# A change to a kernel

A Trainium2 kernel in Tile. Each change is traced through the code before it is run; then its result is given, and at the end why.

## The inputs

From the reference program:

~~~python
D_MODEL = 1024
BATCH = 1
SEQ = 256
DEPTH = 2
N_MEM = 256
XA_HEADS = 4
XA_HEAD_DIM = D_MODEL // XA_HEADS
HEAD_DIM = 64
DIL_GROUPS = ((128, 1), (512, 4), (2048, 16))
N_DIL = len(DIL_GROUPS)
HEADS_PER_GROUP = 8
ATT_WIDTH = N_DIL * HEADS_PER_GROUP * HEAD_DIM
ATT_OUT = HEADS_PER_GROUP * HEAD_DIM
SSD_EXPAND = 2
SSD_INNER = SSD_EXPAND * D_MODEL
SSD_HEAD_DIM = 64
SSD_HEADS = SSD_INNER // SSD_HEAD_DIM
SSD_STATE = 128
SSD_GROUPS = 8
SSD_CONV = 4
SSD_CHUNK = 128
SSD_CONV_CH = SSD_INNER + 2 * SSD_GROUPS * SSD_STATE
N_BRANCH = 2
IN_WIDTH = 3 * ATT_WIDTH + SSD_INNER + SSD_CONV_CH + SSD_HEADS + N_BRANCH * D_MODEL
D_FF = 2816
N_SUBNORMS = 8
EPS = 1e-6
kernel_name = "hybrid_dilated_attn_ssd_macaron_trunk"
_drawn_inputs = setup_inputs
def setup_inputs(seed: int = 0) -> dict:
    key = jax.random.key(seed)
    ks = jax.random.split(key, 32)
    f32 = jnp.float32
    def nrm(k, shape, fan_in):
        return jax.random.normal(k, shape, f32) * (fan_in ** -0.5)
    dt0 = jnp.exp(jax.random.uniform(ks[10], (DEPTH, SSD_HEADS), f32, math.log(1e-3), math.log(1e-1)))
    return {
        "x": jax.random.normal(ks[0], (BATCH, SEQ, D_MODEL), f32),
        "mem": jax.random.normal(ks[1], (BATCH, N_MEM, D_MODEL), f32),
        "norm_g": 1.0 + 0.02 * jax.random.normal(ks[2], (DEPTH, N_SUBNORMS, D_MODEL), f32),
        "ffn1_gate": nrm(ks[3], (DEPTH, D_MODEL, D_FF), D_MODEL),
        "ffn1_up": nrm(ks[4], (DEPTH, D_MODEL, D_FF), D_MODEL),
        "ffn1_down": nrm(ks[5], (DEPTH, D_FF, D_MODEL), D_FF),
        "w_in": nrm(ks[6], (DEPTH, D_MODEL, IN_WIDTH), D_MODEL),
        "b_gate": 0.01 * jax.random.normal(ks[7], (DEPTH, N_BRANCH * D_MODEL), f32),
        "conv_w": nrm(ks[8], (DEPTH, SSD_CONV, SSD_CONV_CH), SSD_CONV),
        "conv_b": 0.01 * jax.random.normal(ks[9], (DEPTH, SSD_CONV_CH), f32),
        "dt_bias": dt0 + jnp.log(-jnp.expm1(-dt0)),
        "a_log": jnp.log(jax.random.uniform(ks[11], (DEPTH, SSD_HEADS), f32, 1.0, 16.0)),
        "d_skip": 1.0 + 0.02 * jax.random.normal(ks[12], (DEPTH, SSD_HEADS), f32),
        "ssd_norm_g": 1.0 + 0.02 * jax.random.normal(ks[13], (DEPTH, SSD_INNER), f32),
        "w_att_out": nrm(ks[14], (DEPTH, ATT_OUT, D_MODEL), ATT_OUT),
        "w_ssd_out": nrm(ks[15], (DEPTH, SSD_INNER, D_MODEL), SSD_INNER),
        "w_o": nrm(ks[16], (DEPTH, D_MODEL, D_MODEL), D_MODEL),
        "mem_norm_g": 1.0 + 0.02 * jax.random.normal(ks[17], (DEPTH, D_MODEL), f32),
        "xa_wq": nrm(ks[18], (DEPTH, D_MODEL, XA_HEADS * XA_HEAD_DIM), D_MODEL),
        "xa_wk": nrm(ks[19], (DEPTH, D_MODEL, XA_HEADS * XA_HEAD_DIM), D_MODEL),
        "xa_wv": nrm(ks[20], (DEPTH, D_MODEL, XA_HEADS * XA_HEAD_DIM), D_MODEL),
        "xa_wo": nrm(ks[21], (DEPTH, XA_HEADS * XA_HEAD_DIM, D_MODEL), XA_HEADS * XA_HEAD_DIM),
        "ffn2_gate": nrm(ks[22], (DEPTH, D_MODEL, D_FF), D_MODEL),
        "ffn2_up": nrm(ks[23], (DEPTH, D_MODEL, D_FF), D_MODEL),
        "ffn2_down": nrm(ks[24], (DEPTH, D_FF, D_MODEL), D_FF),
    }
def setup_inputs(seed=0):
    import zlib
    import numpy as np
    out = dict(_drawn_inputs(seed))
    spreads = {}
    factors = {'b_gate': 8.0, 'conv_b': 4.211, 'd_skip': 5.26, 'ssd_norm_g': 3.176}
    for name, (base, spread) in spreads.items():
        noise = np.random.default_rng([zlib.crc32(name.encode()), seed]).standard_normal(out[name].shape)
        drawn = base * np.exp(spread * noise) if base else spread * noise
        out[name] = __import__('jax').numpy.asarray(drawn.astype(out[name].dtype))
    for name, factor in factors.items():
        out[name] = (out[name] * factor).astype(out[name].dtype)
    return out
~~~

## The kernel

This version passes the check below. Parts that the changes do not touch are left out, as marked.

~~~python
import math
from contextlib import ExitStack
import concourse.bass as bass
import concourse.tile as tile
from concourse import mybir
from concourse._compat import with_exitstack
F32 = mybir.dt.float32
F32R = mybir.dt.float32r
I32 = mybir.dt.int32
AF = mybir.ActivationFunctionType
ALU = mybir.AluOpType
AX = mybir.AxisListType
DEPTH = 2
D = 1024
S = 256
KB = D // 128
FF_UNITS = 2816 // 256
GROUPS = 8
EPS = 1e-6
BIG = 1e30
RAW = 3
NBUF = 5
NT2 = 28
NT1 = 4
SPLIT = 4
FF_TOK = 2
MARGIN = 300
AHEAD = 700
SLACK = 180
LAT_A = 60
LAT_V = 120
LAT_B = 60
URGENT = 14
def ffn_plan(name, l):
    p = [(name + m, l, i) for m in ("_gate", "_up") for i in range(FF_TOK)]
    for j in range(FF_TOK, FF_UNITS):
        p += [(name + "_gate", l, j), (name + "_up", l, j)]
        if j == FF_TOK:
            p += [(name + "_down", l, i) for i in range(FF_TOK - 1)]
        if FF_TOK <= j <= FF_UNITS - SPLIT:
            p.append((name + "_down", l, j - 1))
    return p + [(name + "_down", l, FF_UNITS - SPLIT + i) for i in range(SPLIT)]
def plan():
    p = []
    for l in range(DEPTH):
        p += ffn_plan("ffn1", l)
        p += [("dtv", l, 0), ("dtv", l, 1)] + [("vw", l, i) for i in (0, 1)]
        p += [("q", l, 2 * g) for g in range(3)] + [("k", l, 2 * g) for g in range(3)]
        p += [("v", l, 0), ("vw", l, 2), ("vw", l, 3)]
        p += [("q", l, 2 * g + 1) for g in range(3)] + [("k", l, 2 * g + 1) for g in range(3)]
        p += [("gate0", l, u) for u in range(4)] + [("gate1", l, u) for u in range(2)]
        for g in range(GROUPS):
            p.append(("bc", l, g))
# ... lines 54 to 68 left out
PLAN = plan()
WIDE = ("vw", "gate0", "gate1", "z", "xa_wv")
def wide(name, i):
    return name in WIDE or name.endswith(("_gate", "_up")) and i < FF_TOK
@with_exitstack
def tile_trunk(ctx: ExitStack, tc: tile.TileContext, x, mem, gains, hparams, chparams, b_gate, wts, out):
    nc = tc.nc
    pool = lambda name, bufs, **kw: ctx.enter_context(tc.tile_pool(name=name, bufs=bufs, **kw))
    const = pool("const", 1)
    prm = pool("prm", 1)
    wp = pool("wp", 1)
# ... lines 80 to 82 left out
    t2p = pool("t2p", NT2)
# ... lines 84 to 89 left out
    def t2(name, shape=(128, 2, 256), dt=F32):
        return t2p.tile(list(shape), dt, name=name, tag="t2")
    def t1(name, shape=(128, 256), dt=F32):
        return t1p.tile(list(shape), dt, name=name, tag="t1")
    def bt(name, shape, dt=F32):
        return btp.tile(list(shape), dt, name=name, tag=f"bt{shape[1]}")
    def small(name, shape, bufs=2):
        return sm.tile(list(shape), F32, name=name, tag=name, bufs=bufs)
    clk = {"PE": 0.0, "DVE": 0.0, "ACT": 0.0, "POOL": 0.0, "DMA": 0.0, "SP": 0.0}
    avail = {}
    last_read = {}
    bank_use = {}
    patterns = {}
    def cells(ap):
        dims = tuple(tuple(d) for d in ap.ap)
        off = ap.offset % dims[0][0] if dims[0][0] else ap.offset
        key = (off, dims[1:])
        if key not in patterns:
            at = {off}
            for step, n in dims[1:]:
                at = {a + step * i for a in at for i in range(n if step else 1)}
            patterns[key] = frozenset(a // 64 for a in at)
        name = ap.tensor.name
        return [(name, c) for c in patterns[key]]
    size = lambda ap: math.prod(d[1] for d in list(ap.ap)[1:])
    scalars = lambda ins: sum(size(i) == 1 for i in ins[1:])
    in_psum = lambda ap: ap.tensor.name in tag_of
    def pe_cost(op, out, ins, k):
        m, n = size(ins[0]), size(ins[1])
        if op == "transpose":
            return 109
        if ins[0].dtype == F32R:
            return n / 2.4 + 13.4
        return 2 * max(112, 2 * n / 2.4 + (28 if m == 64 else 3))
    table = ["Exp"]
    TABLES = {AF.Silu: "Silu", AF.Exp: "Exp", AF.Tanh: "Exp", AF.Ln: "Ln"}
    def act_cost(op, out, ins, k):
        f = k["func"]
        t = 0
        if f in TABLES and TABLES[f] != table[0]:
            table[0] = TABLES[f]
            t = 1280
        n = 0.836 * size(out) + (50 if in_psum(ins[0]) else 93)
        return t + n + 93 * ("accum_out" in k) + 93 * scalars(ins)
    def dve_cost(op, out, ins, k):
        per = 6.2 if op == "reciprocal" else 0.52 if op == "tensor_scalar" and not in_psum(ins[0]) else 1.04
        return 70 + per * size(ins[0]) + 60 * scalars(ins)
    def pool_cost(op, out, ins, k):
        return 300 + (165 if k.get("op") == ALU.pow else 3.5) * size(out)
    def dma_cost(op, out, ins, k):
        return 4 * 128 * size(out) / 360
    now = lambda: clk["PE"]
    class Engine:
        def __init__(self, name, eng, cost, lat, ahead, slack):
            self.fetch = 1100 if name == "DMA" else 0
            self.name, self.eng, self.cost, self.lat, self.ahead, self.slack = name, eng, cost, lat, ahead, slack
        def io(self, a, k):
            outs = [k["out"]] if "out" in k else [a[0]]
            if "accum_out" in k:
                outs.append(k["accum_out"])
            ins = [v for v in a[0 if "out" in k else 1:] if isinstance(v, bass.AP)]
            ins += [v for n, v in k.items() if n not in ("out", "accum_out") and isinstance(v, bass.AP)]
            return outs, ins
        def at(self, ins):
            t = max((avail.get(c, 0) for ap in ins for c in cells(ap)), default=0)
            return max([t] + [self.bank(ap) for ap in ins])
        def bank(self, ap):
            who, end = bank_use.get(ap.tensor.name, (self.name, 0))
            return 0 if who == self.name else end + LAT_B
        def ok(self, *a, **k):
            outs, ins = self.io(a, k)
            c = now() if self.name == "DMA" else clk[self.name]
            return c <= now() + self.ahead and self.at(ins) <= max(c, now()) + self.slack
        def do(self, what, *a, **k):
            outs, ins = self.io(a, k)
            if self.name == "ACT":
                k2 = dict(k, func=a[2])
            else:
                k2 = k
            start = max(clk[self.name], self.at(ins), self.bank(outs[0]), now() + self.fetch)
            end = start + self.cost(what, outs[0], ins, k2)
            clk[self.name] = end
            for o in outs:
                for c in cells(o):
                    avail[c] = end + self.lat
            for ap in outs + ins:
                if in_psum(ap):
                    bank_use[ap.tensor.name] = (self.name, end)
            for i in ins:
                last_read[i.tensor.name] = max(last_read.get(i.tensor.name, 0), end)
            return getattr(self.eng, what)(*a, **k)
        def __call__(self, what, *a, **k):
            while not self.ok(*a, **k):
                yield
            self.do(what, *a, **k)
    PE = Engine("PE", nc.tensor, pe_cost, 100, 0, -MARGIN)
    ACT = Engine("ACT", nc.scalar, act_cost, LAT_A, AHEAD, SLACK)
    DVE = Engine("DVE", nc.vector, dve_cost, LAT_V, AHEAD, SLACK)
    POOL = Engine("POOL", nc.gpsimd, pool_cost, 60, AHEAD, SLACK)
    DMA = Engine("DMA", nc.sync, dma_cost, 900, 1e9, 0)
    slots = {"ps": [0.0] * 2, "un": [0.0] * 2, "acc": [0.0] * 4}
    tag_of = {}
    def has(tag, n=1):
        return sum(t <= now() for t in slots[tag]) >= n
    def bank(tag, name, shape):
        assert slots[tag], tag
        slots[tag].remove(min(slots[tag]))
        p = (accp if tag == "acc" else psum).tile(list(shape), F32, name=name, tag=tag)
        tag_of[p.tensor.name] = tag
        return p
    def give(p):
        slots[tag_of[p.tensor.name]].append(last_read[p.tensor.name] + 100)
    def ps(name, shape=(128, 2, 256)):
        return bank("ps", name, shape)
    def un(name, shape=(128, 2, 256)):
        while not has("un"):
            idle()
        return bank("un", name, shape)
    def acc_tile(name):
        return bank("acc", name, (128, 512))
    tasks = []
    def spawn(gen):
        tasks.append(gen)
        return gen
    def tick():
        if 8 * (st["dve"] - 2 * st["got"]) + max(0, 16 - st["pos"]) < URGENT:
            feed()
        for t in list(tasks):
            try:
                next(t)
            except StopIteration:
                tasks.remove(t)
        feed()
    stuck = [0]
    def idle():
        t = now()
        tick()
        if now() == t:
            clk["PE"] += 50
            stuck[0] += 1
            if stuck[0] > 2000:
                raise RuntimeError(f"the schedule is stuck: {[t.__name__ for t in tasks]}")
        else:
            stuck[0] = 0
    def until(t):
        while t in tasks:
            idle()
    h = [const.tile([128, D], F32, name=f"h{t}") for t in range(2)]
    for c in (slice(0, 512), slice(512, 1024)):
        DMA.do("dma_start", h[0][:, c], x[:128, c])
    def gain(ap):
        g = gp.tile([128, D], F32, name="gain")
        DMA.do("dma_start", g, ap.partition_broadcast(128))
        return g
    first_gain = gain(gains[0, 0])
    ii = sm.tile([128, 128], I32, name="ii", bufs=1)
    nc.gpsimd.iota(ii, pattern=[[1, 128]], base=0, channel_multiplier=-1)
    ident = const.tile([128, 128], F32, name="ident")
    nc.vector.tensor_scalar(ident, ii, 0.0, None, op0=ALU.is_equal)
    causal = const.tile([128, 128], F32, name="causal")
    nc.vector.tensor_scalar(causal, ii, 0.0, None, op0=ALU.is_ge)
    after = const.tile([128, 128], F32, name="after")
    nc.vector.tensor_scalar(after, ii, 0.0, None, op0=ALU.is_lt)
    nhalf = const.tile([128, 1], F32, name="nhalf")
# ... lines 254 to 259 left out
    def half(i):
        u, a = divmod(i, 2)
        n = 1152 if PLAN[u][0] == "dtv" else 2048
        return u, a, n, slice(a * n // 2, (a + 1) * n // 2)
    def feed():
# ... lines 265 to 275 left out
        while st["act"] < st["dma"] and st["act"] // 2 < st["freed"] + NBUF:
# ... lines 277 to 279 left out
            if a == 0:
                units[u] = (wp.tile([128, 2048], F32R, name="wh", bufs=NBUF),
                            wp.tile([128, 2048], F32R, name="wl", bufs=NBUF))
# ... lines 283 to 286 left out
        while st["dma"] < total and raw_free and raw_free[0] <= now():
            raw_free.pop(0)
            u, a, n, s = half(st["dma"])
            raw = wp.tile([128, 1024], F32, name="raw", bufs=RAW)[:, :n // 2]
            DMA.do("dma_start", raw, wts[u][:, s])
            raws[st["dma"]] = raw
            st["dma"] += 1
    def get(name, l, i):
        u = st["got"]
        assert PLAN[u] == (name, l, i), (PLAN[u], name, l, i)
        st["got"] += 1
        st["pos"] = 0
        while u not in units:
            assert u < st["freed"] + NBUF, "weights"
            idle()
        wh, wl = units[u]
        k, n = dict(dtv=(4, 1152)).get(name, (2 if name in ROWS else 4 if wide(name, i) else KB, 2048))
        v = lambda w: w[:, :n].rearrange("p (k c) -> p k c", k=k)
        return v(wh), v(wl), u
    def drop(w):
        order_freed.add(w[2])
        while st["freed"] in order_freed:
            order_freed.remove(st["freed"])
            st["freed"] += 1
    def wait(*aps, tag="ps", n=1):
        while not has(tag, n) or PE.at(aps) + MARGIN > now():
            yield
    def split(hi, lo, src):
        yield from ACT("activation", hi, src, AF.Copy)
        yield from DVE("tensor_sub", lo, src, hi.bitcast(F32))
    def mm1(o, a, b, start, stop):
        if not start and o.ap[-1][1] == 512:
            tick()
        while PE.at((a, b)) > now():
            idle()
        PE.do("matmul", o, a, b, start=start, stop=stop)
    def mm3(o, a, b, start, stop):
        tick()
        st["pos"] += 1
        mm1(o, a[0], b[0], start, False)
        mm1(o, a[0], b[1], False, False)
        mm1(o, a[1], b[0], False, stop)
    def mm3t(o, a, b, start, stop):
        yield from PE("matmul", o, a[0], b[0], start=start, stop=False)
        yield from PE("matmul", o, a[0], b[1], start=False, stop=False)
        yield from PE("matmul", o, a[1], b[0], start=False, stop=stop)
    both = lambda p, *ix: (p[0][ix], p[1][ix])
    al = slice(None)
    tok = lambda t: slice(t * 128, (t + 1) * 128)
    blk = tok
    blk2 = lambda u: slice(u * 256, (u + 1) * 256)
    def xk(xx, k, cols):
        tiles = xx[k // 2]
        return tiles[0][:, k % 2, cols], tiles[1][:, k % 2, cols]
    def wide_pass(o, ws, xx, t):
        for i, w in enumerate(ws):
            tok_major(o, w, xx, t, 4 * i, 4)
# ... lines 344 to 356 left out
    def feat_major(o, w, xx):
        for f in range(2):
            for k in range(KB):
                mm3(o[:, f], both(w, al, k, blk(f)), xk(xx, k, al), k == 0, k == KB - 1)
        drop(w)
    def tok_major(o, w, xx, t, k0=0, kn=KB):
        for k in range(k0, k0 + kn):
            mm3(o, xk(xx, k, tok(t)), both(w, al, k - k0, al), k == 0, k == KB - 1)
    def row_mm(acc, w, xx, t, first, last, mid=None):
        for hf in range(2):
            for k in range(2):
                mm3(acc[t][hf], (xx[0][:, k, tok(t)], xx[1][:, k, tok(t)]), both(w, al, k, HV[hf]),
                    first and k == 0, last and k == 1)
            if hf == 0 and mid:
                mid()
    def accs():
        while not has("acc", 4):
            idle()
        return [[acc_tile("acc") for _ in range(2)] for _ in range(2)]
    def split_tiles(name, n=4):
        return [(t2(name + "h", dt=F32R), t2(name + "l", dt=F32R)) for _ in range(n)]
    def x_tiles():
        xx = [tuple(xtp.tile([128, 2, 256], F32R, name="xT" + c, tag="xT") for c in "hl") for _ in range(4)]
        for p in xx:
            for a in p:
                avail.update((c, math.inf) for c in cells(a))
        return xx
    HV = [slice(0, 512), slice(512, 1024)]
    halves = lambda a: lambda hf: a[:, HV[hf]]
    def squares(src, hf, ms):
        junk = t2("junk", (128, 512))
        yield from ACT("activation", junk, src(hf), AF.Square, scale=1.0 / 32, accum_out=ms[:, hf:hf + 1])
    def root(ms):
        r = small("r", [128, 1], 4)
        yield from POOL("tensor_scalar", r, ms[:, 0:1], ms[:, 1:2], EPS, op0=ALU.add, op1=ALU.add)
        yield from POOL("tensor_tensor", r, r, nhalf, op=ALU.pow)
        return r
    def normed(xx, src, r, g, t):
# ... lines 395 to 399 left out
        for hf, xn in enumerate(xs):
            yield from wait(xn)
            p = ps("xT", (128, 2, 2, 128))
            for i in range(4):
# ... lines 404 to 408 left out
    def prenorm(xx, src, g, t):
        ms = small("ms", [128, 2], 6)
        for hf in range(2):
            yield from squares(src, hf, ms)
        r = yield from root(ms)
        yield from normed(xx, src, r, g, t)
    def boundary(post, half, pre, xx):
        gs = [gain(post), gain(pre) if xx is not None else None]
# ... lines 417 to 457 left out
    def row_units(name, l, n, src, chain):
        acc = accs()
        for i in range(n - SPLIT):
            xx = src(i)
            w = get(name, l, i)
            for t in range(2):
                row_mm(acc, w, xx, t, i == 0, False)
            drop(w)
        m = n - SPLIT
        return row_finish(acc, lambda i: get(name, l, m + i), lambda i: src(m + i), SPLIT, m == 0, chain)
    def ffn(name, l, xx, ready, make_chain, early=lambda: None):
        hts = {}
        def act(j, g, u):
            s = t2("silu")
            yield from ACT("activation", s, g, AF.Silu)
            give(g)
            yield from DVE("tensor_mul", s, s, u)
            give(u)
            yield from split(*hts[j], s)
        def gate_tok(res, p):
            s = t2("hm0", (128, 512))
            yield from ACT("activation", s, p, AF.Silu)
            give(p)
            res.append(s)
        def act_tok(res, t, p):
# ... lines 483 to 486 left out
            give(p)
            yield from wait(s)
            pt = ps("hT", (128, 2, 2, 128))
            for i in range(4):
# ... lines 491 to 494 left out
        def new_h(j):
            hts[j] = (t2("hth", dt=F32R), t2("htl", dt=F32R))
# ... lines 497 to 514 left out
        acc = None
        def down(j):
            until(pend[0])
            until(pend[j])
            w = get(name + "_down", l, j)
            for t in range(2):
                row_mm(acc, w, hts[j], t, j == 0, False)
            drop(w)
# ... lines 523 to 541 left out
        def hidden(i):
            until(pend[m + i])
            return hts[m + i]
        return row_finish(acc, lambda i: get(name + "_down", l, m + i), hidden, SPLIT, False, chain)
    masks = []
    def make_masks():
        for qt in range(2):
            nk = 128 * (qt + 1)
            m = const.tile([128, 3, nk], F32, name=f"mask{qt}")
            it = t2p.tile([128, nk], I32, name="diff", tag="t2")
# ... lines 552 to 557 left out
            for gi, d in ((1, 4), (2, 16)):
                mod = t2p.tile([128, nk], I32, name="mod", tag="t2")
# ... lines 560 to 563 left out
    def load_params(l):
        chp = prm.tile([128, 192], F32, name="chp", bufs=1)
        DMA.do("dma_start", chp, chparams[l])
        hp = prm.tile([128, 3, 32], F32, name="hp", bufs=1)
        DMA.do("dma_start", hp, hparams[l].partition_broadcast(128))
        return chp, hp
    def mix(l, xx, ready, params, kv):
# ... lines 571 to 578 left out
        acsD = dram.tile([32, 256], F32, name="acsD")
        def decays(dt_raw):
# ... lines 581 to 601 left out
            for t in range(2):
                yield from DVE("scalar_tensor_tensor", r4(a[:, t]), dt[:, :, t], -1.0, r4(na), op0=ALU.mult, op1=ALU.mult)
            yield from wait(a)
            pa = ps("pa", (128, 512))
            for t in range(2):
                yield from PE("matmul", pa[:, t * 32:t * 32 + 32], causal, a[:, t], start=True, stop=True)
            yield from PE("matmul", pa[:, 64:96], after, a[:, 0], start=True, stop=True)
            for t in range(2):
                yield from PE("matmul", pa[:32, 128 + t * 128:256 + t * 128], a[:, t], causal, start=True, stop=True)
            yield from DVE("tensor_scalar", nacs.rearrange("p t h -> p (t h)"), pa[:, :64], -1.0, None, op0=ALU.mult)
            yield from ACT("activation", ea.rearrange("p t h -> p (t h)"), pa[:, 32:96], AF.Exp)
            acsT = small("acsT", [32, 256], 1)
            yield from DVE("tensor_copy", acsT, pa[:32, 128:384])
            give(pa)
            yield from DMA("dma_start", acsD, acsT)
            while DMA.at((acsD,)) > now():
                yield
        vt = [None] * 6
        def evac_v(i, t, p, a):
            if vt[i] is None:
                vt[i] = t2("v")
            if t is None:
                yield from ACT("activation", vt[i], p, AF.Copy)
            else:
                yield from ACT("activation", vt[i][:, t], p[:, a:a + 256], AF.Copy)
            give(p)
        dt_raw = small("dt_raw", [128, 2, 32], 1)
        def evac_dt(t, p):
            yield from DVE("tensor_copy", dt_raw[:, t], p[:, :32])
            yield from evac_v(0, t, p, 32)
        def evac_vw(a, t, p):
            for h_ in range(2):
                if vt[a + 2 * h_] is None:
                    vt[a + 2 * h_] = t2("v")
                yield from ACT("activation", vt[a + 2 * h_][:, t], p[:, blk2(h_)], AF.Copy)
            give(p)
        wd = {}
        for t in range(2):
            p = un("dtv", (128, 512))
            for i in range(2):
                if t == 0:
                    wd[i] = get("dtv", l, i)
                tok_major(p[:, :288], wd[i], xx, t, 4 * i, 4)
                if t == 1:
                    drop(wd[i])
            spawn(evac_dt(t, p))
            p = un("v1", (128, 512))
            for i in range(2):
                if t == 0:
                    wd[2 + i] = get("vw", l, i)
                tok_major(p, wd[2 + i], xx, t, 4 * i, 4)
                if t == 1:
                    drop(wd[2 + i])
            spawn(evac_vw(2, t, p))
        decay_task = spawn(decays(dt_raw))
        def late_v():
            w = get("v", l, 0)
            p = un("v")
            for t in range(2):
                tok_major(p[:, t], w, xx, t)
            drop(w)
            spawn(evac_v(1, None, p, 0))
            wide_units("vw", l, 1, xx, lambda t, p: spawn(evac_vw(3, t, p)))
        qs, ks = [None] * 6, [None] * 6
        def evac_qk(dst, i, p, scale):
            dst[i] = t2("qk")
            yield from ACT("activation", dst[i], p, AF.Copy, scale=scale)
            give(p)
        def qk(o):
            for name, dst, sc in (("q", qs, -0.125), ("k", ks, 1.0)):
                for g in range(3):
                    p = un(name)
                    feat_major(p, get(name, l, 2 * g + o), xx)
                    last = spawn(evac_qk(dst, 2 * g + o, p, sc))
            return last
        att = [None, None]
        p_free = [4]
        def head(i, hh, po, prev):
            hb = slice((hh % 2) * 64, (hh % 2) * 64 + 64)
            P = []
            while p_free[0] < 2:
                yield
            p_free[0] -= 2
            for qt in range(2):
                nk = 128 * (qt + 1)
                per = 512 // nk if nk == 256 else 3
                pt = bt("P", (128, 3 * nk))
                mn, msk = 3e38, masks[qt].rearrange("p g k -> p (g k)")
                for g0 in range(0, 3, per):
                    gs = range(g0, min(3, g0 + per))
                    yield from wait(*[t[i // 2 + 2 * g] for g in gs for t in (qs, ks)], tag="acc")
                    sc = acc_tile("sc")
                    for g in gs:
                        yield from PE("matmul", sc[:, (g - g0) * nk:(g - g0 + 1) * nk], qs[2 * g + i // 2][hb, i % 2, tok(qt)],
                                         ks[2 * g + i // 2][hb, i % 2, :nk], start=True, stop=True)
                    part = slice(g0 * nk, (g0 + len(gs)) * nk)
                    low = small("mn", [128, 1], 8)
                    yield from DVE("tensor_tensor_reduce", out=pt[:, part], in0=sc[:, :len(gs) * nk], in1=msk[:, part],
                                                   scale=1.0, scalar=mn, op0=ALU.add, op1=ALU.min, accum_out=low)
                    mn = low
                    give(sc)
                P.append((pt, mn))
            dens = []
            for pt, mn in P:
                den = small("den", [128, 1], 4)
                yield from ACT("activation", pt, pt, AF.Exp, scale=-1.0, bias=mn, accum_out=den)
                dens.append(den)
            for (pt, mn), den in zip(P, dens):
                yield from DVE("reciprocal", den, den)
                yield from DVE("tensor_scalar", pt, pt, den, None, op0=ALU.mult)
            while prev is not None and prev in tasks:
                yield
            if po[0] is None:
                while not has("ps"):
                    yield
                po[0] = ps("o", (128, 256))
            P0, P1 = P[0][0], P[1][0]
            for g in range(3):
                yield from wait(P0, P1)
                pp = ps("pT", (128, 512))
                yield from PE("transpose", pp[:, 0:128], P0[:, blk(g)], ident)
                yield from PE("transpose", pp[:, 128:256], P1[:, g * 256:g * 256 + 128], ident)
                yield from PE("transpose", pp[:, 256:384], P1[:, g * 256 + 128:g * 256 + 256], ident)
                pT = t2("pT", (128, 384))
                if g == 1:
                    yield from DVE("tensor_copy", pT, pp[:, :384])
                else:
                    yield from ACT("activation", pT, pp[:, :384], AF.Copy)
                give(pp)
                vv = vt[2 * g + hh // 4]
                vs = slice((hh % 4) * 64, (hh % 4) * 64 + 64)
                yield from PE("matmul", po[0][hb, :256], vv[:, 0, vs], pT[:, :256], start=g == 0, stop=False)
                yield from PE("matmul", po[0][hb, 128:256], vv[:, 1, vs], pT[:, 256:384], start=False, stop=g == 2)
                if g == 2:
                    p_free[0] += 2
            if hh % 2 == 1:
                yield from split(att[i // 2][0][:, i % 2], att[i // 2][1][:, i % 2], po[0])
                give(po[0])
        def attention(after_q):
            prev = None
            for i in range(4):
                if i % 2 == 0:
                    while after_q[i // 2] is None or after_q[i // 2] in tasks:
                        yield
                    att[i // 2] = split_tiles("att", 1)[0]
                po = [None]
                for hh in (2 * i, 2 * i + 1):
                    prev = spawn(head(i, hh, po, prev))
            while prev in tasks:
                yield
        after_q = [None, None]
        att_task = spawn(attention(after_q))
        after_q[0] = qk(0)
        late_v()
        after_q[1] = qk(1)
        def gate_bias(which):
            bg = gp.tile([128, D], F32, name="gain")
            DMA.do("dma_start", bg, b_gate[l, which].partition_broadcast(128))
            return bg
        def gate_act(p, bg, b, t, res):
            g = t2("gate", (128, 512))
            yield from DVE("tensor_tensor", g, p, bg[:, HV[b]], op=ALU.add)
            give(p)
            yield from ACT("activation", g, g, AF.Tanh, scale=0.5)
            res[t][b] = g
        def gate_block(which, bg, b, res):
            wide_units(f"gate{which}", l, b, xx, lambda t, p: spawn(gate_act(p, bg, b, t, res)))
        m0, g1 = [[None] * 2, [None] * 2], [[None] * 2, [None] * 2]
        bg = gate_bias(0)
# ... lines 771 to 774 left out
        def conv(p, b0, step, res):
            xr, o = t2("raw_xbc"), t2("conv")
            yield from ACT("activation", xr, p, AF.Copy)
            give(p)
            for f in range(2):
                b = b0 + f * step
                yield from DVE("tensor_scalar", o[:, f], xr[:, f], cw[:, b, 3:4], cb[:, b:b + 1], op0=ALU.mult, op1=ALU.add)
            for k in (2, 1, 0):
                for f in range(2):
                    b = b0 + f * step
                    sh = 3 - k
                    yield from DVE("scalar_tensor_tensor", o[:, f, sh:], xr[:, f, :S - sh], cw[:, b, k:k + 1], o[:, f, sh:],
                                                   op0=ALU.mult, op1=ALU.add)
            yield from ACT("activation", o, o, AF.Silu)
            res.append(o)
        def z_gate(p, res):
            zt = t2("zt")
            yield from ACT("activation", zt, p.rearrange("p (g c) -> p g c", g=2), AF.Silu)
            give(p)
            res.append(zt)
        def decay_block(g, W, cbm, rxs, rz):
            h4 = slice(4 * g, 4 * g + 4)
            while decay_task in tasks:
                yield
            for c in range(2):
                ab = t2("ab", (128, 4, 128))
                yield from DMA("dma_start", ab, acsD[h4, tok(c)].partition_broadcast(128))
                W.append(ab)
            for c in range(2):
                for r in range(4):
                    yield from POOL("tensor_scalar", W[c][:, r], W[c][:, r], nacs[:, c, 4 * g + r:4 * g + r + 1], 0.0,
                                 op0=ALU.add, op1=ALU.min)
            while len(rz) < 2 or not rxs:
                yield
            for c in range(2):
                yield from ACT("activation", W[c], W[c], AF.Exp)
            while not cbm:
                yield
            for c in range(2):
                yield from DVE("tensor_tensor", W[c], W[c], cbm[0][:, c][:, None, :].to_broadcast([128, 4, 128]), op=ALU.mult)
        def ssd(g, rBC, rxs, rz, yy):
            h4 = slice(4 * g, 4 * g + 4)
            heads4 = lambda a: a.rearrange("p (r d) -> p r d", d=64)
            wide = lambda a: a[:, :, None].to_broadcast([128, 4, 64])
            W, cbs = [], []
            decay = spawn(decay_block(g, W, cbs, rxs, rz))
            while not rBC:
                yield
            BC = rBC[0]
            yield from wait(BC)
            pc = ps("cb", (128, 512))
            for c in range(2):
# ... lines 827 to 837 left out
            xs = rxs[0]
            yield from wait(xs)
            px = ps("xsT")
            for c in range(2):
# ... lines 842 to 853 left out
            while decay in tasks:
                yield
            yield from wait(xdd, *W, n=2)
            po, py = ps("yoff"), ps("y")
            yield from PE("matmul", po[:, 0], bT, xdd, start=True, stop=True)
# ... lines 859 to 873 left out
            for c in range(2):
                yield from DVE("tensor_tensor", y[:, c], y[:, c], rz[c][:, g % 2], op=ALU.mult)
            ms = small("gms", [128, 2], 2)
            for c in range(2):
                junk = t1("junk")
                yield from ACT("activation", junk, y[:, c], AF.Square, scale=1.0 / 16, accum_out=ms[:, c:c + 1])
            r = small("gr", [128, 2], 2)
            yield from POOL("tensor_scalar", ms, ms, EPS, None, op0=ALU.add)
            yield from POOL("tensor_tensor", r, ms, nhalf.to_broadcast([128, 2]), op=ALU.pow)
            for c in range(2):
                yield from ACT("activation", y[:, c], y[:, c], AF.Copy, scale=r[:, c:c + 1])
            yield from wait(y)
            pT = ps("yT")
            for f in range(2):
                for c in range(2):
                    yield from PE("transpose", pT[:, f, tok(c)], y[:, c, blk(f)], ident)
            yh, yl = t2("yh", dt=F32R), t2("yl", dt=F32R)
            for f in range(2):
                yield from ACT("activation", yh[:, f], pT[:, f], AF.Copy, scale=sg[:, 2 * g + f:2 * g + f + 1])
            for f in range(2):
                yield from DVE("scalar_tensor_tensor", yl[:, f], pT[:, f], sg[:, 2 * g + f:2 * g + f + 1],
                             yh[:, f].bitcast(F32), op0=ALU.mult, op1=ALU.subtract)
            give(pT)
            yy.extend((yh, yl))
        def group_units(g):
            if g % 2 == 0:
                rzs.append([])
            rBC, rxs, rz, yy = [], [], rzs[-1], []
            task = spawn(ssd(g, rBC, rxs, rz, yy))
            p = un("BC")
            feat_major(p, get("bc", l, g), xx)
            spawn(conv(p, 16 + g, GROUPS, rBC))
            if g >= 2:
                ssd_out(g - 2)
            p = un("xs")
            feat_major(p, get("xs", l, g), xx)
            spawn(conv(p, 2 * g, 1, rxs))
            if g == 1:
                attend()
            if g % 2 == 0:
                wide_units("z", l, g // 2, xx, lambda t, p: spawn(z_gate(p, rz)))
            return task, yy
        ssd_acc = []
        def ssd_out(g):
            until(groups[g][0])
            if not ssd_acc:
                ssd_acc.extend(accs())
            w = get("ssd_out", l, g)
            for t in range(2):
                row_mm(ssd_acc, w, groups[g][1], t, g == 0, False)
            drop(w)
        def merge0(acc):
            for b in range(2):
                for t in range(2):
                    yield from DVE("scalar_tensor_tensor", m0[t][b], m0[t][b], 1.0, acc[t][b], op0=ALU.add, op1=ALU.mult)
                    give(acc[t][b])
        def attend():
            until(att_task)
            acc = accs()
            for i in range(2):
                w = get("att_out", l, i)
                for t in range(2):
                    row_mm(acc, w, att[i], t, i == 0, i == 1)
                drop(w)
            spawn(merge0(acc))
        groups, rzs = [], []
        for g in range(GROUPS):
            groups.append(group_units(g))
            if g == 3:
                gate_block(1, bg, 1, g1)
            if g == 4:
                kv["norm"]()
        ssd_out(6)
        acc = ssd_acc
        for u in range(3):
            kv["key"](u)
        mm = split_tiles("m")
        def merge(t):
            for b in range(2):
                m = t2("m", (128, 512))
                yield from DVE("scalar_tensor_tensor", m, g1[t][b], 1.0, acc[t][b], op0=ALU.add, op1=ALU.mult)
                give(acc[t][b])
                yield from DVE("tensor_tensor", m, m, m0[t][b], op=ALU.add)
                yield from wait(m)
                p = ps("mT", (128, 2, 2, 128))
                for i in range(4):
                    yield from PE("transpose", p[:, i // 2, i % 2], m[:, blk(i)], ident)
                for i in range(2):
                    hi, lo = mm[2 * b + i]
                    yield from ACT("activation", hi[:, :, tok(t)], p[:, i], AF.Copy, scale=0.5)
                    yield from DVE("scalar_tensor_tensor", lo[:, :, tok(t)], p[:, i], 0.5, hi[:, :, tok(t)].bitcast(F32),
                                                   op0=ALU.mult, op1=ALU.subtract)
                give(p)
        until(groups[7][0])
        w = get("ssd_out", l, 7)
        ms = []
        for t in range(2):
            row_mm(acc, w, groups[7][1], t, False, True)
            ms.append(spawn(merge(t)))
        drop(w)
        kv["key"](3)
# ... lines 975 to 978 left out
    def xattn(l, xx, K, V):
        qh = []
        def evac_q(p):
            hi, lo = t2("xqh", dt=F32R), t2("xql", dt=F32R)
            yield from ACT("activation", hi, p, AF.Copy, scale=-1.0 / 16)
            yield from DVE("scalar_tensor_tensor", lo, p, -1.0 / 16, hi.bitcast(F32), op0=ALU.mult, op1=ALU.subtract)
            give(p)
            qh.append((hi, lo))
        O = [None] * 4
        def head(hd, ev):
            while ev in tasks:
                yield
            yield from wait(*qh[hd])
            sc = ps("xs")
            for qt in range(2):
                for k in range(2):
                    yield from mm3t(sc[:, qt], both(qh[hd], al, k, tok(qt)), both(K[hd], al, k, al), k == 0, k == 1)
            mn = small("xmn", [128, 2], 2)
            yield from DVE("tensor_reduce", out=mn, in_=sc, op=ALU.min, axis=AX.X)
            P = t2("xP")
            den = small("xden", [128, 2], 2)
            for qt in range(2):
                yield from ACT("activation", P[:, qt], sc[:, qt], AF.Exp, scale=-1.0, bias=mn[:, qt:qt + 1],
                                     accum_out=den[:, qt:qt + 1])
            give(sc)
            yield from DVE("reciprocal", den, den)
            for qt in range(2):
                yield from DVE("tensor_scalar", P[:, qt], P[:, qt], den[:, qt:qt + 1], None, op0=ALU.mult)
            yield from wait(P)
            pT = ps("xpT")
            for mt in range(2):
                for qt in range(2):
                    yield from PE("transpose", pT[:, mt, tok(qt)], P[:, qt, blk(mt)], ident)
            ph, pl = t2("ph", dt=F32R), t2("pl", dt=F32R)
            yield from split(ph, pl, pT)
            give(pT)
            while not has("ps") or None in V[hd // 2]:
                yield
            o = ps("xo")
            for f in range(2):
                for mt in range(2):
                    yield from mm3t(o[:, f], both(V[hd // 2][mt], al, blk(2 * (hd % 2) + f)), (ph[:, mt], pl[:, mt]), mt == 0, mt == 1)
            oh, ol = t2("oh", dt=F32R), t2("ol", dt=F32R)
            yield from split(oh, ol, o)
            give(o)
            O[hd] = (oh, ol)
# ... lines 1025 to 1039 left out
        def early():
            if l == 0:
                spawn(make_masks())
            par.append(load_params(l))
        ready = ffn("ffn1", l, xx, ready, lambda: boundary(gains[l, 1], True, gains[l, 2], xu), early)
        K, V, mx = [], {}, []
        def norm_mem():
            g = gain(gains[l, 8])
            mx.extend(split_tiles("mem"))
            for t in range(2):
                m = [t2("mem", (128, 512)) for _ in range(2)]
                for hf in range(2):
                    DMA.do("dma_start", m[hf], mem[t * 128:(t + 1) * 128, HV[hf]])
                yield from prenorm(mx, lambda hf: m[hf], g, t)
        def start_norm():
            kv["task"] = spawn(norm_mem())
        def evac_kv(dst, p):
            hl = (t2("kvh", dt=F32R), t2("kvl", dt=F32R))
            yield from split(*hl, p)
            give(p)
            dst.append(hl)
        def key(hd):
            until(kv["task"])
            p = un("xk")
            feat_major(p, get("xa_wk", l, hd), mx)
            spawn(evac_kv(K, p))
        def evac_v(b, t, p):
            hl = (t2("kvh", (128, 512), F32R), t2("kvl", (128, 512), F32R))
            yield from split(*hl, p)
            give(p)
            V[b][t] = hl
        def value(b):
            V[b] = [None, None]
            wide_units("xa_wv", l, b, mx, lambda t, p: spawn(evac_v(b, t, p)))
# ... lines 1074 to 1081 left out
        def attended(i):
            until(heads[i])
            return O[i]
# ... lines 1085 to 1090 left out
ROWS = ("ffn1_down", "ffn2_down", "att_out", "ssd_out", "w_o", "xa_wo")
def _pack(inputs):
    import numpy as np
    A = {k: np.asarray(v) for k, v in inputs.items()}
    def cols(w):
        f = w.shape[1]
        return w.reshape(8, 128, f // 256, 256).transpose(2, 1, 0, 3).reshape(f // 256, 128, 2048)
    def wide_cols(w):
        b = w.shape[1] // 512
        return w.reshape(2, 4, 128, b, 512).transpose(3, 0, 2, 1, 4).reshape(2 * b, 128, 2048)
    def rows(w):
        k = w.shape[0]
        return w.reshape(k // 256, 2, 128, 1024).transpose(0, 2, 1, 3).reshape(k // 256, 128, 2048)
    chs, packs = [], {}
    for l in range(DEPTH):
# ... lines 1106 to 1114 left out
        B, C = xbc[:, 2048:3072], xbc[:, 3072:]
# ... lines 1116 to 1118 left out
        part = lambda i: v[:, 256 * i:256 * i + 256]
# ... lines 1120 to 1133 left out
        part = lambda a: a.reshape(a.shape[0] // 128, 128, -1).transpose(1, 0, 2).reshape(128, -1)
# ... lines 1135 to 1144 left out
_ORDER = ["x", "mem", "gains", "hparams", "chparams", "b_gate", "wts"]
def kernel(**inputs):
# ... lines 1147 to 1152 left out
    for name in _ORDER:
        a = np.ascontiguousarray(packed[name])
        arrays[f"in_{name}"] = a
        args.append(nc.dram_tensor(f"in_{name}", a.shape, mybir.dt.from_np(a.dtype), kind="ExternalInput").ap())
    args.append(nc.dram_tensor("out_h", (S, D), F32, kind="ExternalOutput").ap())
# ... lines 1158 to 1162 left out
~~~

## The check

Each version is built for the chip and then run in the instruction-level simulator with its race detector on. The run must end, and the outputs must be finite and agree with the reference within bounds. A version can fail by a data race, a semaphore race, a deadlock, NaN or inf, wrong values, a read of memory that it has not written, or a refusal by the build. The simulator fills memory that was never written with NaN and refuses most reads of bytes that still belong to an earlier tile. Tile gives a tile its slot at its first write; tiles of one tag take their slots in the order in which the code first writes them, while other ready work may be reordered; a deadlock over slots is found when the kernel is built.

## Change 1, to the kernel above

~~~diff
--- before.py
+++ after.py
@@ -27,8 +27,9 @@
 MARGIN = 300
 AHEAD = 700
 SLACK = 180
-LAT_A = 60
+LAT_A = 130
 LAT_V = 120
+LAT_P = 200
 LAT_B = 60
 URGENT = 14
 def ffn_plan(name, l):
@@ -120,7 +121,9 @@
             return 109
         if ins[0].dtype == F32R:
             return n / 2.4 + 13.4
-        return 2 * max(112, 2 * n / 2.4 + (28 if m == 64 else 3))
+        if m == 64 or out.ap[0][1] == 64 or list(ins[0].ap)[0][1] == 64:
+            return 2 * n / 2.4 + 15
+        return 2 * max(112, 2 * n / 2.4 + 3)
     table = ["Exp"]
     TABLES = {AF.Silu: "Silu", AF.Exp: "Exp", AF.Tanh: "Exp", AF.Ln: "Ln"}
     def act_cost(op, out, ins, k):
@@ -135,7 +138,9 @@
         per = 6.2 if op == "reciprocal" else 0.52 if op == "tensor_scalar" and not in_psum(ins[0]) else 1.04
         return 70 + per * size(ins[0]) + 60 * scalars(ins)
     def pool_cost(op, out, ins, k):
-        return 300 + (165 if k.get("op") == ALU.pow else 3.5) * size(out)
+        if k.get("op") == ALU.pow:
+            return 580 * size(out)
+        return max(475 + 70 * min(size(out) - 1, 2), 300 + 3.5 * size(out))
     def dma_cost(op, out, ins, k):
         return 4 * 128 * size(out) / 360
     now = lambda: clk["PE"]
@@ -182,11 +187,11 @@
             while not self.ok(*a, **k):
                 yield
             self.do(what, *a, **k)
-    PE = Engine("PE", nc.tensor, pe_cost, 100, 0, -MARGIN)
+    PE = Engine("PE", nc.tensor, pe_cost, LAT_P, 0, -MARGIN)
     ACT = Engine("ACT", nc.scalar, act_cost, LAT_A, AHEAD, SLACK)
     DVE = Engine("DVE", nc.vector, dve_cost, LAT_V, AHEAD, SLACK)
     POOL = Engine("POOL", nc.gpsimd, pool_cost, 60, AHEAD, SLACK)
-    DMA = Engine("DMA", nc.sync, dma_cost, 900, 1e9, 0)
+    DMA = Engine("DMA", nc.sync, dma_cost, 1900, 1e9, 0)
     slots = {"ps": [0.0] * 2, "un": [0.0] * 2, "acc": [0.0] * 4}
     tag_of = {}
     def has(tag, n=1):
@@ -676,67 +681,80 @@
             return last
         att = [None, None]
         p_free = [4]
-        def head(i, hh, po, prev):
-            hb = slice((hh % 2) * 64, (hh % 2) * 64 + 64)
-            P = []
-            while p_free[0] < 2:
-                yield
-            p_free[0] -= 2
+        def pair(i, prev):
+            hbs = (slice(0, 64), slice(64, 128))
+            Ps, mns = [[], []], [[], []]
+            while p_free[0] < 4:
+                yield
+            p_free[0] -= 4
             for qt in range(2):
                 nk = 128 * (qt + 1)
                 per = 512 // nk if nk == 256 else 3
-                pt = bt("P", (128, 3 * nk))
-                mn, msk = 3e38, masks[qt].rearrange("p g k -> p (g k)")
+                msk = masks[qt].rearrange("p g k -> p (g k)")
+                mn = [3e38, 3e38]
+                for x in range(2):
+                    Ps[x].append(bt("P", (128, 3 * nk)))
                 for g0 in range(0, 3, per):
                     gs = range(g0, min(3, g0 + per))
-                    yield from wait(*[t[i // 2 + 2 * g] for g in gs for t in (qs, ks)], tag="acc")
-                    sc = acc_tile("sc")
+                    yield from wait(*[t[i // 2 + 2 * g] for g in gs for t in (qs, ks)], tag="acc", n=2)
+                    scs = [acc_tile("sc") for _ in range(2)]
                     for g in gs:
-                        yield from PE("matmul", sc[:, (g - g0) * nk:(g - g0 + 1) * nk], qs[2 * g + i // 2][hb, i % 2, tok(qt)],
-                                         ks[2 * g + i // 2][hb, i % 2, :nk], start=True, stop=True)
+                        for x in range(2):
+                            yield from PE("matmul", scs[x][:, (g - g0) * nk:(g - g0 + 1) * nk],
+                                          qs[2 * g + i // 2][hbs[x], i % 2, tok(qt)],
+                                          ks[2 * g + i // 2][hbs[x], i % 2, :nk], start=True, stop=True)
                     part = slice(g0 * nk, (g0 + len(gs)) * nk)
-                    low = small("mn", [128, 1], 8)
-                    yield from DVE("tensor_tensor_reduce", out=pt[:, part], in0=sc[:, :len(gs) * nk], in1=msk[:, part],
-                                                   scale=1.0, scalar=mn, op0=ALU.add, op1=ALU.min, accum_out=low)
-                    mn = low
-                    give(sc)
-                P.append((pt, mn))
-            dens = []
-            for pt, mn in P:
-                den = small("den", [128, 1], 4)
-                yield from ACT("activation", pt, pt, AF.Exp, scale=-1.0, bias=mn, accum_out=den)
-                dens.append(den)
-            for (pt, mn), den in zip(P, dens):
-                yield from DVE("reciprocal", den, den)
-                yield from DVE("tensor_scalar", pt, pt, den, None, op0=ALU.mult)
+                    for x in range(2):
+                        low = small("mn", [128, 1], 8)
+                        yield from DVE("tensor_tensor_reduce", out=Ps[x][qt][:, part], in0=scs[x][:, :len(gs) * nk],
+                                       in1=msk[:, part], scale=1.0, scalar=mn[x], op0=ALU.add, op1=ALU.min,
+                                       accum_out=low)
+                        mn[x] = low
+                        give(scs[x])
+                for x in range(2):
+                    mns[x].append(mn[x])
+            for x in range(2):
+                dens = []
+                for pt, mn in zip(Ps[x], mns[x]):
+                    den = small("den", [128, 1], 4)
+                    yield from ACT("activation", pt, pt, AF.Exp, scale=-1.0, bias=mn, accum_out=den)
+                    dens.append(den)
+                for pt, den in zip(Ps[x], dens):
+                    yield from DVE("reciprocal", den, den)
+                    yield from DVE("tensor_scalar", pt, pt, den, None, op0=ALU.mult)
             while prev is not None and prev in tasks:
                 yield
-            if po[0] is None:
-                while not has("ps"):
-                    yield
-                po[0] = ps("o", (128, 256))
-            P0, P1 = P[0][0], P[1][0]
+            while not has("acc"):
+                yield
+            po = acc_tile("o")
             for g in range(3):
-                yield from wait(P0, P1)
-                pp = ps("pT", (128, 512))
-                yield from PE("transpose", pp[:, 0:128], P0[:, blk(g)], ident)
-                yield from PE("transpose", pp[:, 128:256], P1[:, g * 256:g * 256 + 128], ident)
-                yield from PE("transpose", pp[:, 256:384], P1[:, g * 256 + 128:g * 256 + 256], ident)
-                pT = t2("pT", (128, 384))
-                if g == 1:
-                    yield from DVE("tensor_copy", pT, pp[:, :384])
-                else:
-                    yield from ACT("activation", pT, pp[:, :384], AF.Copy)
-                give(pp)
-                vv = vt[2 * g + hh // 4]
-                vs = slice((hh % 4) * 64, (hh % 4) * 64 + 64)
-                yield from PE("matmul", po[0][hb, :256], vv[:, 0, vs], pT[:, :256], start=g == 0, stop=False)
-                yield from PE("matmul", po[0][hb, 128:256], vv[:, 1, vs], pT[:, 256:384], start=False, stop=g == 2)
+                yield from wait(*Ps[0], *Ps[1], n=2)
+                pps, pTs = [ps("pT", (128, 512)) for _ in range(2)], []
+                for x in range(2):
+                    P0, P1 = Ps[x]
+                    yield from PE("transpose", pps[x][:, 0:128], P0[:, blk(g)], ident)
+                    yield from PE("transpose", pps[x][:, 128:256], P1[:, g * 256:g * 256 + 128], ident)
+                    yield from PE("transpose", pps[x][:, 256:384], P1[:, g * 256 + 128:g * 256 + 256], ident)
                 if g == 2:
-                    p_free[0] += 2
-            if hh % 2 == 1:
-                yield from split(att[i // 2][0][:, i % 2], att[i // 2][1][:, i % 2], po[0])
-                give(po[0])
+                    p_free[0] += 4
+                for x in range(2):
+                    pT = t2("pT", (128, 384))
+                    if g == 1:
+                        yield from DVE("tensor_copy", pT, pps[x][:, :384])
+                    else:
+                        yield from ACT("activation", pT, pps[x][:, :384], AF.Copy)
+                    give(pps[x])
+                    pTs.append(pT)
+                yield from wait(*pTs, n=0)
+                vv = vt[2 * g + i // 2]
+                for kt, qq in ((0, slice(0, 256)), (1, slice(128, 256))):
+                    for x in range(2):
+                        hh = 2 * i + x
+                        vs = slice((hh % 4) * 64, (hh % 4) * 64 + 64)
+                        yield from PE("matmul", po[hbs[x], qq], vv[:, kt, vs], pTs[x][:, :256] if kt == 0 else pTs[x][:, 256:384],
+                                      start=g == 0 and kt == 0, stop=g == 2 and kt == 1)
+            yield from split(att[i // 2][0][:, i % 2], att[i // 2][1][:, i % 2], po[:, :256])
+            give(po)
         def attention(after_q):
             prev = None
             for i in range(4):
@@ -744,9 +762,7 @@
                     while after_q[i // 2] is None or after_q[i // 2] in tasks:
                         yield
                     att[i // 2] = split_tiles("att", 1)[0]
-                po = [None]
-                for hh in (2 * i, 2 * i + 1):
-                    prev = spawn(head(i, hh, po, prev))
+                prev = spawn(pair(i, prev))
             while prev in tasks:
                 yield
         after_q = [None, None]
~~~

### Trace

1. The hunks in order.
 - Constants: `LAT_A` 60 to 130, new `LAT_P = 200`. These are Python model numbers.
 - `pe_cost`: a new branch reads `out.ap[0][1]` and the partition count of `ins[0]`.
 - `pool_cost`: new formulas.
 - `PE` latency becomes `LAT_P`, and `DMA` latency becomes 1900.
 - `head` becomes `pair`: two heads in one generator. It touches tags `acc` (scores and now `o`), `ps` (two `pT`), `bt384`, `bt768`, `mn`, `den` and `t2`, plus `p_free`, the matmul order and the start/stop flags.
 - `attention` spawns one `pair` per i and no longer builds `po`.

2. Do the model edits reach an instruction operand? `clk`, `avail`, `slots` and `last_read` only decide when a generator emits its next call. Tile still derives the semaphores from the emitted accesses. `out.ap[0][1]` is safe, since `mm1` already indexes `o.ap[-1][1]`. `LAT_P` is defined at module level before `PE` is built. A transpose returns 109 before the new branch. So the edits change trace order only, and that matters where slots are scarce (step 8).

3. Scores. Slots `acc` = 4 banks, and each `acc_tile` is (128,512) F32 = 2048 bytes = one bank.
 - For qt=0, nk=128 and per=3: one trip, g=0,1,2, columns 0:128, 128:256, 256:384.
 - For qt=1, nk=256 and per=2: trips g0=0 (columns 0:256, 256:512) and g0=2 (0:256).
 - `wait(..., tag="acc", n=2)` is followed at once by two `acc_tile` calls with no yield between, so another task cannot take the second.
 - Row tiles: x=0 contracts partitions 0-63 and x=1 contracts 64-127. Can two row tiles write one bank together, which the Trainium skill's PSUM page calls a collision? `scs[x][:, ...]` gives each x its own tile and bank. Every write to `scs[0]` comes from rows 0-63, and every write to `scs[1]` from rows 64-127. That closes it.
 - Each score matmul has `start=True`. A later one in the bank clears bits but not data, and nothing accumulates there.

4. Minimum chain and `P` tiles.
 - `mn = [3e38, 3e38]` restarts for each qt. Trip one uses the float, trip two the previous `low` of the same x. `mns[x]` ends as [qt0, qt1].
 - `mn` tiles per pair: 2 for qt0 plus 4 for qt1 = 6, within bufs=8. The later `for pt, mn in zip(...)` rebinds the list name `mn`, but no line uses the list afterwards.
 - `den`: 4 per pair, bufs=4, each last used in its own `tensor_scalar`.
 - `bt384`: Ps[0][0] and Ps[1][0]. `bt768`: Ps[0][1] and Ps[1][1]. That is two live of each. The old code with `p_free = [4]` let two heads hold one of each tag, so the peak per tag is equal. The buffer count itself stands in omitted lines.
 - `part` writes 0:384 for qt0, and 0:512 then 512:768 for qt1. All columns are written before `Exp` reads the tile whole.

5. `p_free`. Pair 0 takes 4, so pair 1 yields at `while p_free[0] < 4`. Pair 0 adds 4 at g==2, after its last transposes have been emitted, and these are the last readers of the P tiles. Pair 1 stands ahead of pair 2 in `tasks`, so it gets the count first. Could pair 2 overtake and then wait on `prev` for ever? `tick` walks `list(tasks)` in spawn order, so pair 1 always tests first. No cycle there.

6. Output bank `po`.
 - `while not has("acc")`, then `po = acc_tile("o")`. Pair i holds one `acc`, and pair i+1 needs 2 of the other 3. Pair i+1 allocates its own `po` only once `prev` has left `tasks`.
 - `po` is first written at g=0, before `p_free` rises at g=2. The next pair's `sc` tiles therefore follow it in first-write order.
 - Other `acc` users: `attend` runs `until(att_task)` before `accs()`, and the first `ssd_out` is at g=2, after that. No one holding acc waits for attention.
 - Accumulation order at g=0: kt0/x0 start, columns 0:256, partitions 0-63; kt0/x1 start, partitions 64-127; then kt1/x0 without start on 128:256; then kt1/x1. Does the second start wipe x0's bits? The Trainium skill's PSUM page gives the clear as the bank times the quadrants written. x0 is quadrants 0-1 and x1 is 2-3, so x0's bits stay set and kt1 adds. At g=1 and g=2 no start occurs.
 - These are two column tiles with K=128 in one bank, a case the same page permits. Both start at legal partitions, 0 and 64.
 - `split(..., po[:, :256])` reads columns 0:256 on all 128 partitions, all written. The ACT and DVE operands are [128,256], with one PSUM input for `tensor_sub`. `give(po)` follows a read, so `last_read` has the name.

7. Transposes and `ps`.
 - `wait(*Ps[0], *Ps[1], n=2)`, then both `ps` at once. Each `pps[x]` gets columns 0:128, 128:256 and 256:384, and the copy reads :384. The pair holds no `ps` while waiting for two, since `po` moved to `acc`. `ssd` likewise asks for `n=2` before taking `po, py`.
 - `wait(*pTs, n=0)`: `has("ps", 0)` is always true, so only readiness counts.
 - Index check: the old `vt[2*g+hh//4]` with hh=2i+x equals `vt[2*g+i//2]`. `vs` uses (hh % 4)*64: i=1,x=1 gives 192:256; i=3,x=1 has hh=7 and gives 192:256 too. The halves of pT are :256 (keys block 0, both query blocks) and 256:384 (keys block 1, query block 1), landing in 0:256 and 128:256. Correct.
 - Who writes `vt[1],[3],[5]` before pair 2? `late_v` precedes `qk(1)`, whose six `un` tiles can be obtained only after the two `un` banks of the V evacuations are given back. Those writes are traced earlier.

8. Tag `t2`, 28 slots. The long-lived tiles are vt 6, q/k 12, att up to 4, m0 4 and g1 2. The sum of 28 is not reached together, because the first six q/k end with pair 1. The new need is two `pT` live before either is read, where the old loop needed one. Pairs also overlap scores with the previous values only after `p_free` rises at g=2, so attention may run later against the gates and group 0.
 - With only pair 3 unfinished: vt 3 + q/k 6 + att 4 + m0 4 + g1 2 = 19. Two z tiles and yh/yl make 23, and two `pT` make 25. Group 1's `raw_xbc`, `conv` and `ab` tiles come on top if its tasks run before attention ends.
 - Is that a certain deadlock? `group_units(1)` stops at `until(att_task)`. How far attention lags then depends on the clock model and on omitted lines of `ssd`, `feed` and `wide_units`. Attention is spawned before the gates and `z`, so its pairs poll first in each tick. The printed lines show a tighter margin, not a cycle.

9. Remaining places. `attention` ends with `while prev in tasks`, and the last pair implies the earlier ones through `prev`. `att[i // 2]` is assigned before `spawn(pair(i, prev))`. Local `x` shadows the input `x` only inside `pair`, which never uses that input. `decays` still waits on `DMA.at((acsD,))`, now for longer. The weight assertion depends on get/drop order, which is unchanged.

10. Weighing. Indices, banks, row tiles and column tiles agree. The riskiest new access is the interleaved accumulation into one `po` bank, closed by `po[hbs[x], qq]` keeping each start in its own quadrants. The residual risk is slot pressure on `t2`, a possible deadlock at build and not a shown one. A pass is the forecast.

Verdict before the run: it passes the check (chance of passing: 71 in 100).

### Result

The version deadlocked.

~~~text
DeadlockException: Deadlock detected!
Tile conv_5538 (needed by I-5557, InstTensorScalarPtr from kernel.py::185) is waiting for a slot of tag 't2' of pool 't2p' (bufs=28); all of that tag's slots are held by ab_5280, ab_5282, ab_5543, ab_5545, conv_5364, gate_3379, gate_3480, gate_3556, gate_3647, gate_3690, gate_3726, gate_4878, gate_4949, mem_5527, mem_5528, memh_5260, memh_5262, memh_5264, memh_5266, meml_5261, meml_5263, meml_5265, meml_5267, raw_xbc_5537, yh_5440, yl_5441, zt_5208, zt_5257.
Tile raw_5623 (needed by I-5624, InstDMACopy from kernel.py::185) is waiting for a slot of tag 'raw' (without tag= or offset=, a tile's tag is its name) of pool 'wp' (bufs=3); all of that tag's slots are held by raw_5501, raw_5518, raw_5569.
If the tiles on a line above must be live at the same time, raise bufs= for their tag or give some of them another tag.
  line 1174, in kernel: with tile.TileContext(nc) as tc:
~~~

## Trying a fix

All 28 `t2` slots are held: 8 `gate`, 8 `memh`/`meml`, 2 `mem`, 4 `ab`, 2 `zt`, `yh`, `yl`, `conv_5364`, `raw_xbc_5537`. `conv_5538` would be the 29th. The mem tiles date it after `kv["norm"]()` at g == 4, not step 8's attention window. `decay_block` takes two `ab` slots as soon as a group starts, so two groups hold four beside `norm_mem`'s ten. The change's model numbers, likely `DMA` latency 1900 and the dearer `pool_cost`, move the trace so that all 28 lifetimes meet; `raw_5623` is a further stalled wait. A repair must lower demand without restoring the numbers. More `t2` slots would need SBUF whose free total is not printed. From g == 2 tag `bt768` is idle, since `attend` has waited for attention, and `pair` proved two slots of 3072 bytes; an `ab` needs 2048.

~~~diff
--- before.py
+++ after.py
@@ -811,8 +811,11 @@
         def decay_block(g, W, cbm, rxs, rz):
             h4 = slice(4 * g, 4 * g + 4)
-            while decay_task in tasks:
+            while decay_task in tasks or g > 2 and groups[g - 1][0] in tasks:
                 yield
             for c in range(2):
-                ab = t2("ab", (128, 4, 128))
+                if g < 2:
+                    ab = t2("ab", (128, 4, 128))
+                else:
+                    ab = btp.tile([128, 4, 128], F32, name="ab", tag="bt768")
                 yield from DMA("dma_start", ab, acsD[h4, tok(c)].partition_broadcast(128))
                 W.append(ab)
~~~

The four listed `ab` tiles leave `t2`, so that moment needs 25 of 28 slots. `bt768` gets two tiles per group, and the new wait emits them only after the previous group's last read of its own, so no cycle arises there. Groups 0 and 1 keep `t2`, away from the `P` tiles. The risks are a later `decay` keeping other tiles of a group longer, likely `t1`, and a tight `t2` count in layer 1 or at the merge. A pass is somewhat likelier than not. Chance of passing: 66 in 100.

The patched version passed the check.

The run confirms that this schedule builds and passes without `ab` in `t2` from group 2 on; not run on a chip. The patch cures the slot shortage for this schedule. From group 3 it gives up loading `ab` while the previous `ssd` runs, and no run tested that wait apart from the new tag. That `bt768` is idle, and that `W` has no later reader, rests partly on left-out lines, a guess.

## Why change 1 failed

The deciding rule is that a tile's first write needs a free slot of its tag, and a slot comes free only after the tile's last use. A full tag is only a wait while some holder's last use can still be issued without the waiting write. The message reports that all 28 `t2` slots were held when `conv_5538` needed one and that the build found no way on. It does not print which wait kept each holder from its last use.

Before the change nothing structural kept `norm_mem`, two groups' `ab` and the other live tiles within the 28 slots together: only the emission order did, and it followed the old costs and the old attention code. The change altered both, and no run separates them, so the part given to `DMA` latency 1900 and `pool_cost` stays a guess.

On a chip. The build stops while the instructions are being ordered, so no program exists and nothing reaches a chip.

The trace in hindsight. Step 8 went wrong. It suspected `t2` but counted only the end of attention, and closed with "a tighter margin, not a cycle". None of the 28 holders is a `v`, `qk`, `att` or `pT` tile.

No step visited `if g == 4: kv["norm"]()`, where `mx.extend(split_tiles("mem"))` claims eight slots and `m` two more. Step 2 had correctly said that the model edits change the trace order and that this matters where slots are scarce, yet that was applied to one phase only.

The printed code gave most of the sum: gates 8, memory 10, `zt` 2, two groups' `ab` 4, `yh`/`yl` 2, makes 26. Only two slots were then left for every `raw_xbc`, `conv`, `junk` and other temporary.

Step 8 rightly said that its first sum of 28 "is not reached together"; its second sum, with pair 3 unfinished and with `z`, `yh`/`yl` and `pT` tiles added, came to 25. The patched version has the same `pair` and leaves groups 0 and 1 on `t2`, so the attention-phase pressure that the step named was not fatal there.

To carry over. When a change alters the order of emission, by its cost model or by its code, add up the live tiles of each nearly full tag in every phase whose order can move, not only in the rewritten one. Where the sum passes the slots, ask whether a holder's last use can still come before the waiting write. Here that means wherever long-lived tiles such as `memh`/`meml` are claimed while several groups are in flight.
